# A change to a kernel

A Trainium2 kernel in Tile. Each change is traced through the code before it is run; then its result is given, and at the end why.

## The inputs

From the reference program:

~~~python
D_MODEL = 1024
BATCH = 1
SEQ = 256
DEPTH = 2
HEAD_DIM = 64
BLOCK = 128
A_Q_HEADS = 8
A_KV_HEADS = 2
A_WINDOW = 128
B_Q_HEADS = 8
B_KV_HEADS = 2
CMP_LEN = 32
CMP_STRIDE = 16
CMP_HIDDEN = 128
SLC_LEN = 64
N_SLC = 16
N_LOCAL_SLC = 2
B_WINDOW = 512
D_FF = 2816
CONV_WIDTH = 3
ROPE_THETA = 10000.0
EPS = 1e-6
TINY = 1e-30
A_WIDTH = A_Q_HEADS * HEAD_DIM
A_KV_WIDTH = A_KV_HEADS * HEAD_DIM
B_WIDTH = B_Q_HEADS * HEAD_DIM
B_KV_WIDTH = B_KV_HEADS * HEAD_DIM
N_NSA_GATES = 3 * B_Q_HEADS
IN_SIZES = (A_WIDTH, A_KV_WIDTH, A_KV_WIDTH,
            B_WIDTH, B_KV_WIDTH, B_KV_WIDTH, B_KV_WIDTH, B_KV_WIDTH, B_KV_WIDTH, B_KV_WIDTH,
            N_NSA_GATES, D_MODEL, D_MODEL)
IN_COLS = sum(IN_SIZES)
kernel_name = 'hybrid_swa_sink_nsa_convffn'
_drawn_inputs = setup_inputs
def setup_inputs(seed: int = 0) -> dict:
    key = jax.random.key(seed)
    ks = jax.random.split(key, 20)
    f32 = jnp.float32
    def nrm(k, shape, scale):
        return scale * jax.random.normal(k, shape, f32)
    x = nrm(ks[0], (BATCH, SEQ, D_MODEL), 1.0)
    positions = jnp.broadcast_to(jnp.arange(SEQ, dtype=jnp.int32)[None, :], (BATCH, SEQ))
    return {
        'x': x,
        'positions': positions,
        'attn_pre_gain': 1.0 + nrm(ks[1], (DEPTH, D_MODEL), 0.05),
        'attn_post_gain': 1.0 + nrm(ks[2], (DEPTH, D_MODEL), 0.05),
        'ffn_pre_gain': 1.0 + nrm(ks[3], (DEPTH, D_MODEL), 0.05),
        'ffn_post_gain': 1.0 + nrm(ks[4], (DEPTH, D_MODEL), 0.05),
        'w_in': nrm(ks[5], (DEPTH, D_MODEL, IN_COLS), D_MODEL ** -0.5),
        'attn_sinks': nrm(ks[6], (DEPTH, A_Q_HEADS), 1.0),
        'cmp_pos_emb': nrm(ks[7], (DEPTH, 2, CMP_LEN, HEAD_DIM), 0.1),
        'cmp_w1': nrm(ks[8], (DEPTH, 2, CMP_LEN * HEAD_DIM, CMP_HIDDEN), (CMP_LEN * HEAD_DIM) ** -0.5),
        'cmp_b1': nrm(ks[9], (DEPTH, 2, CMP_HIDDEN), 0.01),
        'cmp_w2': nrm(ks[10], (DEPTH, 2, CMP_HIDDEN, HEAD_DIM), CMP_HIDDEN ** -0.5),
        'w_branch_a': nrm(ks[11], (DEPTH, A_WIDTH, D_MODEL), A_WIDTH ** -0.5),
        'w_branch_b': nrm(ks[12], (DEPTH, B_WIDTH, D_MODEL), B_WIDTH ** -0.5),
        'w_out': nrm(ks[13], (DEPTH, D_MODEL, D_MODEL), D_MODEL ** -0.5),
        'ffn_w_up': nrm(ks[14], (DEPTH, D_MODEL, 2 * D_FF), D_MODEL ** -0.5),
        'ffn_conv_w': nrm(ks[15], (DEPTH, CONV_WIDTH, 2 * D_FF), CONV_WIDTH ** -0.5),
        'ffn_conv_b': nrm(ks[16], (DEPTH, 2 * D_FF), 0.01),
        'ffn_w_down': nrm(ks[17], (DEPTH, D_FF, D_MODEL), D_FF ** -0.5),
    }
def setup_inputs(seed=0):
    import zlib
    import numpy as np
    out = dict(_drawn_inputs(seed))
    spreads = {}
    factors = {'cmp_b1': 5.087, 'ffn_conv_b': 4.811}
    for name, (base, spread) in spreads.items():
        noise = np.random.default_rng([zlib.crc32(name.encode()), seed]).standard_normal(out[name].shape)
        drawn = base * np.exp(spread * noise) if base else spread * noise
        out[name] = __import__('jax').numpy.asarray(drawn.astype(out[name].dtype))
    for name, factor in factors.items():
        out[name] = (out[name] * factor).astype(out[name].dtype)
    return out
~~~

## The kernel

This version passes the check below. Parts that the changes do not touch are left out, as marked.

~~~python
import heapq
import math
from contextlib import ExitStack, nullcontext
import concourse.bass as bass
import concourse.tile as tile
from concourse import mybir
from concourse._compat import with_exitstack
F32 = mybir.dt.float32
F32R = mybir.dt.float32r
I32 = mybir.dt.int32
AF = mybir.ActivationFunctionType
ALU = mybir.AluOpType
AX = mybir.AxisListType
P = 128
T = 256
D = 1024
KD = D // P
DEPTH = 2
DFF = 2816
NJ = DFF // P
# ... lines 21 to 37 left out
def r32(ap):
    return ap.bitcast(F32)
IN_TILES = [(0, 512), (512, 512), (1536, 512), (2048, 280), (1024, 512), (2328, 384), (2712, 384), (3096, 512), (3608, 512)]
MANUAL = None
MANUAL0 = {mybir.EngineType.PE, mybir.EngineType.DVE, mybir.EngineType.Activation}
PLAN = {'A': (23, 24, 24, 34), 'B0': (39, 43), 'B1': (49, 53, 58, 64), 'C': 66, 'S': (56, 75)}
DL = {'qa0': 2, 'qa1': 13, 'ka': 6, 'qb0': 8, 'qr0': 8, 'qb1': 2, 'qr1': 4, 'cb0': 1, 'cb1': 3, 'ks': 1, 'kw': 6, 'pT': (3, 3, 2), 'pv': 4, 'hT': 1, 'ge': 3, 'pj': 4, 'cT': 5, 'cv': 9, 'yT': 1, 'h0': 5, 'h1': 4, 'uf': 0, 'x0': 3, 'x1': 3}
WARM = (6, 2, 3)
FIRST = [(0, 0), (1, 0), (0, 1), (1, 1), (0, 2), (1, 2), (0, 3), (1, 3)]
EARLY = {4: ("sg", 2), 6: ("sg", 2), 8: ("kB", 1)}
CMPI = (0, 0, 0, 0, 4, 6, 7, 8)
AH = (2, 2, 2, 3, 2, 2, 2, 2, 2)
TG = True
TE = False
UD = ()
OA = False
# ... lines 54 to 61 left out
):
    nc = tc.nc
    act, dve, pool, pe = nc.scalar, nc.vector, nc.gpsimd, nc.tensor
    cp = ctx.enter_context(tc.tile_pool(name="cp", bufs=1))
    wp = ctx.enter_context(tc.tile_pool(name="wp", bufs=4))
    ap_ = ctx.enter_context(tc.tile_pool(name="ap", bufs=1))
    sp = ctx.enter_context(tc.tile_pool(name="sp", bufs=4))
    ps = ctx.enter_context(tc.tile_pool(name="ps", bufs=2, space=bass.MemoryType.PSUM))
    if MANUAL:
        ctx.enter_context(tc.manual_schedule(engines=MANUAL))
# ... lines 72 to 75 left out
    def bank(tag):
        return ps.tile([P, 512], F32, tag=tag, name=nm(tag))
    def k4(dt=F32):
        return sp.tile([P, D], dt, tag="k4", bufs=3, name=nm("k4"))
# ... lines 80 to 83 left out
    def small(tag, w, bufs=4, dt=F32):
        return sp.tile([P, w], dt, tag=tag, bufs=bufs, name=nm(tag))
    def big8(tag, bufs):
        return ap_.tile([P, KD, T], F32R, tag=tag, bufs=bufs, name=nm(tag))
    def halves(ap):
        return [ap[:, 0:512], ap[:, 512:1024]]
    def copy(dst, src, scale=1.0):
        return act.activation(dst, src, AF.Copy, scale=scale)
    def sub(dst, a, b):
        return dve.tensor_tensor(dst, a, b, ALU.subtract)
# ... lines 94 to 98 left out
    def later(n, fn):
        at(clock[0] + n, fn)
# ... lines 101 to 103 left out
    def part(fn):
        fn()
        clock[0] += 1
        run_due()
# ... lines 108 to 111 left out
    class Stream:
        def __init__(self):
            self.specs, self.loaded, self.made, self.used, self.front = [], {}, {}, 0, 0
            self.room = {}
        def add(self, src, a, b, tag="w", ahead=2):
            self.specs.append((src, a, b, tag, ahead))
            return len(self.specs) - 1
        def load(self, i):
            src, a, b, tag, _ = self.specs[i]
            st = self.room.pop(i, None)
            if st is None:
                st = wp.tile([P, a, b], F32, tag="st", bufs=4, name=nm("st"))
            nc.sync.dma_start(st, src)
            self.loaded[i] = st, a, b, tag
        def early(self, i, tag, bufs):
            both = ap_.tile([P, 2, 2, 512], F32, tag=tag, bufs=bufs, name=nm("early"))
            self.room[i], self.room[i + 1] = both[:, 0], both[:, 1]
        def make(self, i=None):
            i = self.front if i is None else i
            if i < len(self.specs):
                self.high(i)()
        def high(self, i):
            if i not in self.loaded:
                self.load(i)
            st, a, b, tag = self.loaded.pop(i)
            both = None
            if tag == "w":
                hi = wp.tile([P, a, b], F32R, tag="wh", name=nm("wh"))
                lo = wp.tile([P, a, b], F32R, tag="wl", name=nm("wl"))
            elif tag in ("q8", "kB"):
                both = ap_.tile([P, 2, a, b], F32R, tag=tag, bufs=TAGS[tag], name=nm(tag))
                hi, lo = both[:, 0], both[:, 1]
            elif tag == "split":
                hi = ap_.tile([P, a, b], F32R, tag="kA", name=nm("kA"))
                lo = ap_.tile([P, a, b], F32R, tag="vbd", name=nm("vbd"))
            elif tag == "joint":
                both = wp.tile([P, a, 2, b], F32R, tag="wh", name=nm("wj"))
                hi, lo = both[:, :, 0], both[:, :, 1]
            else:
                hi = ap_.tile([P, a, b], F32R, tag=tag, bufs=TAGS[tag], name=nm(tag))
                lo = ap_.tile([P, a, b], F32R, tag=tag, bufs=TAGS[tag], name=nm(tag))
            copy(hi, st)
            def low():
                sub(lo, st, r32(hi))
                self.made[i] = (hi, lo, both)
                while self.front in self.made:
                    self.front += 1
            return low
        def next(self, a, b):
            while self.front < len(self.specs) and self.front <= self.used + self.specs[self.front][4]:
                self.make()
            assert self.specs[self.used][1:3] == (a, b), (self.used, self.specs[self.used][1:3], (a, b))
            self.used += 1
            return self.made[self.used - 1]
    TAGS = {"kB": 1, "sg": 2, "q8": 3}
    W = Stream()
    def stream_layer(l):
        off = 0
        jn = 0
        def joint(at_):
            nonlocal jn
            while jn < 8 and CMPI[jn] <= at_:
                W.add(cmp_w1[l, jn].rearrange("p (i h) -> p i h", i=4), 4, P, "joint")
                jn += 1
        for i, (c0, w) in enumerate(IN_TILES):
# ... lines 177 to 184 stand in the diff
        for wb in (w_branch_a, w_branch_b):
            v = wb[l].rearrange("(k p) n -> p k n", p=P)
            for n in range(2):
                for c in range(2):
# ... lines 189 to 199 stand in the diff
            if LAG <= j < NJ - 2:
                W.add(wd[:, j - LAG:j - LAG + 1, :], 1, D)
        for j in range(NJ - 4, NJ):
            early[l, j] = W.add(wd[:, j:j + 1, :], 1, D, {NJ - 1: "sg", NJ - 2: "kB"}.get(j, "w"))
    LAG = 2
    early = {}
    for l in range(DEPTH):
        stream_layer(l)
    X = cp.tile([P, 2, D], F32, name="X")
    xv = x[0].rearrange("(t p) d -> p t d", p=P)
    def gain_tile(which, l):
        g = ap_.tile([P, D], F32, tag="gain", bufs=2, name=nm("gain"))
# ... lines 212 to 221 left out
    for h in range(2):
        for t in range(2):
            act.dma_start(halves(X[:, t, :])[h], halves(xv[:, t, :])[h])
    for i in range(4):
        W.load(i)
    last_sq = [None]
    def table(fn):
        act.activation(small("warm", 1, 1), neg_half, fn)
    table(AF.Sin)
    def row_load(start, src):
        n = src.shape[0]
        i = 0
        while i < n:
            r = start + i
            c = min(n - i, P - r % P)
            nc.sync.dma_start(rows[r % P:r % P + c, r // P, :], src[i:i + c])
# ... lines 238 to 241 left out
    sink = cp.tile([P, DEPTH, 8], F32, name="sink")
    nc.sync.dma_start(sink, attn_sinks.partition_broadcast(P))
    for i, (tag, bufs) in EARLY.items():
        W.early(i, tag, bufs)
        W.load(i)
        W.load(i + 1)
# ... lines 248 to 257 left out
    nsink = cp.tile([P, DEPTH, 8], F32, name="nsink")
    vec = cp.tile([P, R_N], F32, name="vec")
    def load_vec(i0, i1):
        b = bank("T")
# ... lines 262 to 266 left out
    def cw(l, c, jj):
        o = R_CW + (l * 3 + c) * 44 + jj
        return vec[:, o:o + 1]
    def cb(l, jj):
        o = R_CB + l * 44 + jj
        return vec[:, o:o + 1]
    VT = [cp.tile([P, n * 64], F32R, name=f"VT{n}") for n in (17, 33)]
    for v in VT:
        pool.memset(r32(v), 0.0)
    tab = cp.tile([P, 4, 2, 64], F32, name="tab")
    def rope_tables():
        pf = small("r_pf", 2, 1)
# ... lines 279 to 281 left out
        for t in range(2):
            dve.tensor_scalar(r[:, t, :], freq, pf[:, t:t + 1], None, ALU.mult)
        dve.tensor_scalar(n, r, 1.0 / (2 * math.pi), MAGIC, ALU.mult, ALU.add)
# ... lines 285 to 288 left out
        for k in (c1, c2, c3):
            dve.scalar_tensor_tensor(r, n, -k, r, ALU.mult, ALU.add)
        dve.tensor_scalar(r, r, 3.1415925, -3.1415925, ALU.min, ALU.max)
        dve.scalar_tensor_tensor(n, r, -1.0, r, ALU.mult, ALU.max)
        dve.tensor_scalar(n, n, -1.0, math.pi / 2, ALU.mult, ALU.add)
        act.activation(s, r, AF.Sin)
        act.activation(c, n, AF.Sin)
        for i, f in ((0, -SCALE), (2, 1.0)):
            for h, g in ((0, -f), (1, f)):
                dd = slice(h * 32, h * 32 + 32)
                pool.tensor_scalar(tab[:, i, :, dd], c, f, None, ALU.mult)
                pool.tensor_scalar(tab[:, i + 1, :, dd], s, g, None, ALU.mult)
    def rstd_of(s2):
        r = small("rstd", 1, 8)
        pool.tensor_scalar(r, s2[:, 0:1], s2[:, 1:2], EPS, ALU.add, ALU.add)
        pool.tensor_tensor(r, r, neg_half, ALU.pow)
        return r
    def mean_sq(halves):
        s2 = small("s2", 2, 6)
        j = k4()
        for n, h in enumerate(halves):
            last_sq[0] = act.activation(j[:, n * 512:(n + 1) * 512], h, AF.Square, scale=1.0 / 32.0, accum_out=s2[:, n:n + 1])
        return s2
    def mm3(o, xh, xl, wh, wl, first, last):
        pe.matmul(o, xh, wh, start=first, stop=False, skip_group_check=True)
        pe.matmul(o, xh, wl, start=False, stop=False, skip_group_check=True)
        pe.matmul(o, xl, wh, start=False, stop=last, skip_group_check=True)
    def t4(src, dst_hi, dst_lo):
        b = bank("T")
        for k in range(4):
            pe.transpose(b[:, k * P:(k + 1) * P], src[:, k * P:(k + 1) * P], ident)
# ... lines 320 to 346 stand in the diff
    def first_T(t, h):
        b = bank("T")
        for k in range(4):
            pe.transpose(b[:, k * P:(k + 1) * P], X[:, t, (h * 4 + k) * P:(h * 4 + k + 1) * P], ident)
        m = k2().rearrange("p (k c) -> p k c", k=4)
        dve.tensor_tensor(m, b.rearrange("p (k c) -> p k c", k=4), gfirst[:, h * 4:h * 4 + 4, None].to_broadcast([P, 4, P]), ALU.mult)
        return m
    def first_split(t, h, m, pair):
        tk = slice(t * P, (t + 1) * P)
# ... lines 356 to 362 stand in the diff
        done = set()
        def products(t, c, bk, chs, w):
            todo = [(tt, p, k) for p in ((0, 0), (0, 1), (1, 0)) for tt in range(2) for k in range(2)] if c == 0 else \
                   [(t, p, k) for p in ((0, 0), (1, 0), (0, 1)) for k in range(2)]
            if c == 0:
                todo = todo[6 * t:6 * t + 6]
            for tt, (xp_, wp_), k in todo:
                tk = slice(tt * P, (tt + 1) * P)
                pe.matmul(bk[tt][:, :w], (xh, xl)[xp_][:, 2 * c + k, tk], chs[c][wp_][:, k, :],
                          start=(c == k == xp_ == wp_ == 0), stop=False, skip_group_check=True)
        def in_tile(i, tag, fin, tmajor=False, hooks={}):
            c0, w = IN_TILES[i]
            bk = [bank(tag) for _ in range(2)]
            chs = {}
            def go(t, c):
                if c not in chs:
                    chs[c] = W.next(2, w)
                ch = chs[c]
                tk = slice(t * P, (t + 1) * P)
                if first and i == 0 and c < 2:
                    products(t, c, bk, chs, w)
                    return
                for k in range(2):
                    kk = 2 * c + k
                    o, wh, wl = bk[t][:, :w], ch[0][:, k, :], ch[1][:, k, :]
                    if i == 2:
                        o = o.rearrange("p (y x d) -> p y x d", x=2, y=2)
                        wh, wl = [v.rearrange("p (x y d) -> p y x d", x=2, y=2) for v in (wh, wl)]
                    mm3(o, xh[:, kk, tk], xl[:, kk, tk], wh, wl, kk == 0, kk == 7)
                if c == 3:
# ... lines 393 to 400 stand in the diff
        rq = [None, None]
        last_exp = [None]
        def heads(b, c0, n):
            return b[:, c0:c0 + n * 64].rearrange("p (h d) -> p h d", h=n)
        def rope(src, t, q, h):
            cs, sn = (tab[:, 0, t], tab[:, 1, t]) if q else (tab[:, 2, t], tab[:, 3, t])
            d = k2()[:, 0:h * 64].rearrange("p (h d) -> p h d", h=h)
            e = k2()[:, 0:h * 64].rearrange("p (h d) -> p h d", h=h)
            dve.scalar_tensor_tensor(d, src, rs[t], cs[:, None, :].to_broadcast([P, h, 64]), ALU.mult, ALU.mult)
            for a, b in ((0, 32), (32, 0)):
                dve.scalar_tensor_tensor(e[:, :, a:a + 32], src[:, :, b:b + 32], rs[t],
                                         sn[:, None, a:a + 32].to_broadcast([P, h, 32]), ALU.mult, ALU.mult)
            dve.tensor_tensor(d, d, e, ALU.add)
            return d
        def stack_T(stk, dst, key, n):
            def fn():
                b = bank("T")
                for h in range(4):
                    pe.transpose(b[:, h * P:(h + 1) * P].bitcast(F32R), stk[:, h * P:(h + 1) * P], ident_r)
                copy(dst, b.rearrange("p (h c) -> p h c", h=4) if n == 0 else b.rearrange("p (g s c) -> p g s c", g=2, s=2))
                done.add(key)
            return fn
        def q_rot(qT, t, h0, src, key, delays, exp_after=None):
            d = rope(src, t, True, 4 * len(delays))
            for i, delay in enumerate(delays):
# ... lines 426 to 428 left out
                hi = copy(sv[:, :, 0, :], di)
                if exp_after is not None:
                    with tc.issue_after(hi.ins):
                        table(exp_after)
                    exp_after = None
                sub(sv[:, :, 1, :], di, r32(sv[:, :, 0, :]))
                h = h0 + 4 * i
                later(delay, stack_T(stk, qT[:, h:h + 4, t * P:(t + 1) * P], (key[0], t, h // 4), 0))
        def q_raw(qT, t, h0, src, key, delay):
            if rq[t] is None:
                rq[t] = small("rq", 1)
                pool.tensor_scalar(rq[t], rs[t], -SCALE, None, ALU.mult)
            stk = k2(F32R)
            sv = stk.rearrange("p (h a d) -> p h a d", h=4, a=2)
            copy(sv[:, :, 0, :], src, scale=rq[t])
            dve.scalar_tensor_tensor(sv[:, :, 1, :], src, rq[t], r32(sv[:, :, 0, :]), ALU.mult, ALU.subtract)
            later(delay, stack_T(stk, qT[:, h0:h0 + 4, t * P:(t + 1) * P], key, 0))
        def k_rot(t, src, dsts):
            d = rope(src, t, False, 2 * len(dsts))
            for i, (kT, key, delay) in enumerate(dsts):
# ... lines 449 to 451 left out
                copy(sv[:, :, 0], kb)
                sub(sv[:, :, 1], kb, r32(sv[:, :, 0]))
                later(delay, stack_T(stk, kT[:, :, :, t * P:(t + 1) * P], key, 1))
        def v_split(V, n, t, src, keys):
# ... lines 456 to 458 left out
            copy(vh, src, scale=rs[t])
            dve.scalar_tensor_tensor(vl, src, rs[t], r32(vh), ALU.mult, ALU.subtract)
            done.update(keys)
        qA, qB, qR = big8("q8", 3), big8("q8", 3), big8("q8", 3)
        kA = ap_.tile([P, 2, 2, T], F32R, tag="kA", name=nm("kA"))
        kB = ap_.tile([P, 2, 2, 2, T], F32R, tag="kB", name=nm("kB"))
        kS, kW = kB[:, 0], kB[:, 1]
        vA, vB = VT
        OB = [[None, None], [None, None]]
# ... lines 468 to 472 left out
        def fin_a(t, b):
# ... lines 474 to 479 left out
        def fin_c(t, b):
            q_rot(qB, t, 4, heads(b, 0, 4), ("qB", t, 1), (DL["qb1"],))
            q_raw(qR, t, 4, heads(b, 0, 4), ("qR", t, 1), DL["qr1"])
            for kd in range(2):
                kvd[t][kd] = k2()
                dv = kvd[t][kd][:, 0:256].rearrange("p (g a d) -> p g a d", g=2, a=2)
                src = heads(b, 256 + kd * 128, 2)
# ... lines 487 to 507 left out
        class Unit:
# ... lines 509 to 511 left out
            def scores(self):
                t, g, ns, nk = self.t, self.g, self.ns, self.nk
# ... lines 514 to 516 left out
                hp = 512 // w
                self.pt = (k4() if w > P else k2())[:, 0:4 * w].rearrange("p (h s c) -> p h s c", h=4, s=ns)
                self.mn, self.dn = small("mn", 4 * ns, 4), small("dn", 4 * ns, 4)
                for h0 in range(0, 4, hp):
# ... lines 521 to 527 left out
                    for h in range(hp):
                        for s in range(ns):
                            hh = h0 + h
# ... lines 531 to 537 left out
                            last_exp[0] = act.activation(self.pt[:, hh, s, :], sm[:, :nk], AF.Exp, bias=self.mn[:, i:i + 1],
                                           scale=-1.0, accum_out=self.dn[:, i:i + 1])
# ... lines 540 to 543 left out
            def probs_T(self):
                t, g, ns = self.t, self.g, self.ns
# ... lines 546 to 568 left out
            def values(self):
                t, g = self.t, self.g
                first = OB[self.br][g] is None
                if first:
                    OB[self.br][g] = bank("O")
                ov = OB[self.br][g].rearrange("p (k c) -> p k c", k=2)[:, :, t * P:(t + 1) * P]
                for s, kb, ph, pl in self.ph:
                    V = self.sets[s][1]
                    for par in range(2):
# ... lines 578 to 583 left out
                        first = False
# ... lines 585 to 666 left out
        def cmp_gelu(kd):
# ... lines 668 to 671 left out
            if kd == 0:
                hh = k1(F32R)[:, 0:64].rearrange("p (s c) -> p s c", s=2)
                copy(hh[:, 0], z3, scale=0.5)
                dve.scalar_tensor_tensor(hh[:, 1], z3, 0.5, r32(hh[:, 0]), ALU.mult, ALU.subtract)
            else:
                zv = z3.rearrange("p (g c) -> p g c", g=2)
                hh = k1(F32R).rearrange("p (s g r c) -> p s g r c", s=2, g=2, r=4)
# ... lines 679 to 709 left out
        def cmp_scores(t):
            kcs = cc["k"]
            assert all(("qR", t, i) in done for i in range(2))
            b = bank("S")
            for h in range(8):
                pe.matmul(b[:, h * 32:h * 32 + 32], qR[:, h, t * P:(t + 1) * P], kcs[:, h // 4].rearrange("p s c -> p (s c)"),
                          start=(h == 0), stop=True, skip_group_check=True)
# ... lines 717 to 720 left out
            dve.tensor_tensor(sm, bv[:, :, 0, :], mk[:, None, :].to_broadcast([P, 8, 16]), ALU.add)
            dve.tensor_tensor(sm, sm, bv[:, :, 1, :], ALU.add)
            mn, dn = small("cmn", 8, 2), small("cdn", 8, 2)
            dve.tensor_reduce(mn, sm, AX.X, ALU.min)
            dve.tensor_scalar(mn, mn, GUARD, None, ALU.min)
            dve.tensor_tensor(sm, mn[:, :, None].to_broadcast([P, 8, 16]), sm, ALU.subtract)
            last_exp[0] = act.activation(sm, sm, AF.Exp)
            dve.tensor_reduce(dn, sm, AX.X, ALU.add)
            dve.tensor_scalar(dn, dn, TINY, None, ALU.max)
            dve.tensor_tensor(dn, dn, GE[t][:, :, 0], ALU.mult)
            dve.reciprocal(dn, dn)
            dve.tensor_tensor(sm, sm, dn[:, :, None].to_broadcast([P, 8, 16]), ALU.mult)
        def cmp_probs_T():
            b = bank("T")
# ... lines 735 to 737 left out
            copy(ph, b[:, 0:256])
            sub(pl, b[:, 0:256], r32(ph))
# ... lines 740 to 755 left out
        for i, (s_, g) in enumerate(((sS, 0), (sS, 1), (sW, 0), (sW, 1))):
# ... lines 757 to 760 left out
        at(c + DL["cT"], cmp_probs_T)
        at(c + DL["cv"], cmp_values)
        for g in range(2):
            at(max(c + DL["cv"], e) + 1, lambda g=g: out_T(1, g))
        def sigmoids(n):
            with tc.issue_after(last_exp[0].ins):
                for t in range(2):
                    s = SG[t][:, n * D:(n + 1) * D]
                    act.activation(s, s, AF.Sigmoid)
        at(max(B(PLAN["S"][0]), B(max(PLAN["C"] + 1, PLAN["B1"][3])) + 1), lambda: sigmoids(0))
        at(max(B(PLAN["S"][1]), B(max(PLAN["C"] + 1, PLAN["B1"][3])) + 1), lambda: sigmoids(1))
        if first:
            with tc.manual_schedule(engines=MANUAL0):
# ... lines 774 to 780 stand in the diff
        cmp_w2_load(0)
        cmp_w2_load(1)
        in_tile(4, "mm", fin_c)
        in_tile(5, "mm", fin_gate(5))
        jn = [0]
        def joint(at_):
            while jn[0] < 8 and CMPI[jn[0]] <= at_:
                n = jn[0]
                jn[0] += 1
                if n % 4 == 3:
                    part(lambda: cmp_hidden(n))
                else:
                    cmp_hidden(n)
        in_tile(6, "mm", fin_gate(6), hooks={(t, c): [lambda p=2 * c + t: joint(p)] for t in range(2) for c in range(4)})
        joint(8)
        for i in range(7, 9):
            in_tile(i, "mm", fin_gate(i))
        gains["attn_post"] = gain_tile(attn_post_gain, l)
        yp = big8("x8", 2), big8("x8", 2)
        def branch(br):
            for n in range(2):
                ch = {}
                for t in range(2):
                    b = bank("mm" if n == 0 else "S")
                    def go(c):
                        if c not in ch:
                            ch[c] = W.next(2, 512)
                        for k in range(2):
                            kk = 2 * c + k
                            tk = slice(t * P, (t + 1) * P)
                            mm3(b, OT[br][:, kk, tk], OT[br][:, 4 + kk, tk], ch[c][0][:, k, :], ch[c][1][:, k, :], kk == 0, kk == 3)
                        if c == 1:
                            s = SG[t][:, br * D + n * 512:br * D + (n + 1) * 512]
                            dve.tensor_tensor(s, b, s, ALU.mult)
                            if br == 1:
                                ya = SG[t][:, n * 512:(n + 1) * 512]
                                dve.tensor_tensor(ya, ya, s, ALU.add)
                                tk = slice(t * P, (t + 1) * P)
                                later(DL["yT"], lambda: t4(ya, yp[0][:, n * 4:n * 4 + 4, tk], yp[1][:, n * 4:n * 4 + 4, tk]))
                    for c in range(2):
                        part(lambda: go(c))
# ... lines 822 to 831 stand in the diff
                ch[k] = W.next(1, D)
            w = ch[k]
# ... lines 834 to 862 stand in the diff
            gains["attn_pre"] = gain_tile(attn_pre_gain, l + 1)
        banks = {}
        def down_bank(t):
# ... lines 866 to 875 stand in the diff
        up_bank, up_w, gs, wdn = {}, {}, {}, {}
        def up(j, half, c0, c1):
            if j not in up_bank:
                up_bank[j] = bank("T" if j % 4 < 2 else "mm")
            if (j, half) not in up_w:
                up_w[j, half] = W.next(8, P)
            wh, wl, _ = up_w[j, half]
            o = up_bank[j][:, half * T + c0:half * T + c1]
            for k in range(8):
                pe.matmul(o, wh[:, k, :], hh[:, k, c0:c1], start=(k == 0), stop=False, skip_group_check=True)
                pe.matmul(o, wh[:, k, :], hl[:, k, c0:c1], start=False, stop=False, skip_group_check=True)
                pe.matmul(o, wl[:, k, :], hh[:, k, c0:c1], start=False, stop=(k == 7), skip_group_check=True)
        ga = {}
        def act_gate(j, half):
            if half == 0:
                ca = ga[j] = conv(up_bank[j], j, 0)
                act.activation(ca, ca, AF.Gelu_apprx_tanh)
                return
            ca = ga.pop(j)
            cv = conv(up_bank.pop(j), 22 + j, 1)
            dve.tensor_tensor(ca, ca, cv, ALU.mult)
            gh, gl = k1(F32R), k1(F32R)
            copy(gh, ca)
            sub(gl, ca, r32(gh))
            gs[j] = (gh, gl)
        def down(j, t, ns=(0, 1)):
            if j not in wdn:
                wdn[j] = W.next(1, D)
            wh, wl, _ = wdn[j]
            gh, gl = gs[j]
            bk = down_bank(t)
            tk = slice(t * P, (t + 1) * P)
            for n in ns:
                nn = slice(n * 512, (n + 1) * 512)
                mm3(bk[n], gh[:, tk], gl[:, tk], wh[:, 0, nn], wl[:, 0, nn], j == 0, j == NJ - 1)
        ub = {t: bank("mm") for t in range(2)}
        uw = {}
        def up_first(t, c):
# ... lines 914 to 931 stand in the diff
                    up_bank[j] = bank("T")
                for half in range(2):
                    pe.transpose(up_bank[j][:, half * T + t * P:half * T + (t + 1) * P],
                                 us[:, half * 256 + j * P:half * 256 + (j + 1) * P], ident)
            if t == 1:
                for j in range(2):
                    for half in range(2):
                        act_gate(j, half)
# ... lines 940 to 945 stand in the diff
            for half in range(2):
# ... lines 947 to 1002 stand in the diff
        row_load(R_CW, ffn_conv_w.rearrange("l c (j p) -> (l c j) p", p=P))
        row_load(R_CB, ffn_conv_b.rearrange("l (j p) -> (l j) p", p=P))
    gfirst = small("gfirst", KD, 1)
    def start():
        z = k2(F32R)
        dve.memset(r32(z), 0.0)
        zb = bank("S")
        def warm(n):
            for _ in range(n):
                pe.matmul(zb, z[:, 0:P], z, start=True, stop=True, skip_group_check=True)
        warm(WARM[0])
        gb = bank("T")
# ... lines 1015 to 1017 left out
        lw0 = W.high(0)
        low0 = first_split(0, 0, m0, xp)
        warm(WARM[1])
        low1 = first_split(1, 0, first_T(1, 0), xp)
# ... lines 1022 to 1025 left out
        W.make(1)
        def second():
            m0, m1 = first_T(0, 1), first_T(1, 1)
            lw = W.high(2)
            lows = [first_split(t, 1, m, xp) for t, m in ((0, m0), (1, m1))]
            lw()
            for f in lows:
                f()
        def rest():
            for t in range(2):
                rs[t] = rstd_of(mean_sq(halves(X[:, t, :])))
            dve.tensor_scalar(nsink, sink, -1.0, None, ALU.mult)
            rope_tables()
            table(AF.Exp)
        steps = {2: [second], 4: [lambda: W.make(3)], 5: [rest]}
        return {FIRST[i]: fns for i, fns in steps.items()}
# ... lines 1042 to 1051 stand in the diff
        'w_branch_a', 'w_branch_b', 'w_out', 'ffn_w_up', 'ffn_conv_w', 'ffn_conv_b', 'ffn_w_down']
_OUTS = [((1, 256, 1024), 'float32')]
def _constants():
    import numpy as np
    c = np.zeros((P, C_W), np.float32)
    c[:, C_ID:C_ID + P] = np.eye(P, dtype=np.float32)
    q = np.arange(P)[:, None]
    k = np.arange(P)[None, :]
    causal = np.where(k > q, BIG, 0.0)
    c[:, C_CAUSAL + P:C_CAUSAL + 256] = causal
    c[:, C_BAND:C_BAND + P] = np.where(k > q, 0.0, BIG)
# ... lines 1063 to 1070 left out
def _layout_w_in(w):
    import numpy as np
    w = np.asarray(w).reshape(DEPTH, 4, 2, P, -1)
    return np.concatenate([w[..., c0:c0 + n].transpose(0, 1, 3, 2, 4).reshape(DEPTH, -1) for c0, n in IN_TILES], axis=1)
def _layout_cmp_w1(w):
    import numpy as np
    return np.asarray(w).reshape(DEPTH, 8, 4, P, P).transpose(0, 1, 3, 2, 4).reshape(DEPTH, 8, P, 4 * P)
def _layout_ffn_w_up(w):
    import numpy as np
    w = np.asarray(w).reshape(DEPTH, KD, P, 2, NJ, P)
    first = w[:, :, :, :, :2].reshape(DEPTH, 4, 2, P, 512).transpose(0, 1, 3, 2, 4).reshape(DEPTH, 4, P, D)
    rest = w[:, :, :, :, 2:].transpose(0, 4, 3, 2, 1, 5).reshape(DEPTH, 2 * NJ - 4, P, D)
    return np.concatenate([first, rest], axis=1)
_LAYOUTS = {"w_in": _layout_w_in, "cmp_w1": _layout_cmp_w1, "ffn_w_up": _layout_ffn_w_up}
# ... lines 1085 to 1088 left out
def kernel(**inputs):
# ... lines 1090 to 1096 left out
    for name in _INS + ["consts"]:
        a = _np.ascontiguousarray(_array(name, inputs))
        arrays[f"in_{name}_dram"] = a
        args.append(nc.dram_tensor(f"in_{name}_dram", a.shape, _mybir.dt.from_np(a.dtype), kind="ExternalInput").ap())
    for i, (shape, dtype) in enumerate(_OUTS):
        dt = _mybir.dt.from_np(_np.dtype(dtype))
        args.append(nc.dram_tensor(f"out_{i}_dram", shape, dt, kind="ExternalOutput").ap())
# ... lines 1104 to 1108 left out
~~~

## The check

Each version is built for the chip and then run in the instruction-level simulator with its race detector on. The run must end, and the outputs must be finite and agree with the reference within bounds. A version can fail by a data race, a semaphore race, a deadlock, NaN or inf, wrong values, a read of memory that it has not written, or a refusal by the build. The simulator fills memory that was never written with NaN and refuses most reads of bytes that still belong to an earlier tile. Tile gives a tile its slot at its first write; tiles of one tag take their slots in the order in which the code first writes them, while other ready work may be reordered; a deadlock over slots is found when the kernel is built.

## Change 1, to the kernel above

~~~diff
--- before.py
+++ after.py
@@ -177,8 +177,11 @@
             for c in range(4):
                 if i == 6:
                     joint(2 * c)
-                W.add(w_in[l, off:off + 2 * P * w].rearrange("(p k n) -> p k n", p=P, k=2), 2, w,
-                      ahead=0 if i == 1 and c < 2 or i == 0 else AH[i])
+                at_home = {0: "q8", 1: "split"}.get(c, "w") if i == 0 and l else "w"
+                n = W.add(w_in[l, off:off + 2 * P * w].rearrange("(p k n) -> p k n", p=P, k=2), 2, w, at_home,
+                          ahead=0 if i == 1 and c < 2 or i == 0 else AH[i])
+                if i == 0:
+                    early[l, "in", c] = n
                 off += 2 * P * w
             if i == 6:
                 joint(8)
@@ -189,11 +192,11 @@
                     W.add(v[:, 2 * c:2 * c + 2, n * 512:(n + 1) * 512], 2, 512)
         wo = w_out[l].rearrange("(k p) n -> p k n", p=P)
         for k in range(8):
-            W.add(wo[:, k:k + 1, :], 1, D, {2: "kB", 5: "split", 6: "sg", 7: "sg"}.get(k, "w"))
+            W.add(wo[:, k:k + 1, :], 1, D, {2: "kB", 5: "split", 6: "sg", 7: "q8"}.get(k, "w"), ahead=2 if k < 3 else 0)
         wd = ffn_w_down[l].rearrange("(j p) n -> p j n", p=P)
         wu = ffn_w_up[l]
         for c in range(4):
-            W.add(wu[c].rearrange("p (k n) -> p k n", k=2), 2, 512, "q8" if c == 0 else "w", ahead=0)
+            W.add(wu[c].rearrange("p (k n) -> p k n", k=2), 2, 512, "kB" if c == 0 else "w", ahead=0)
         for j in range(2, NJ):
             for half in range(2):
                 W.add(wu[2 * j + half].rearrange("p (k n) -> p k n", k=8), 8, P, ahead=0 if j < 3 else 2)
@@ -320,27 +323,25 @@
         bv = b.rearrange("p (k c) -> p k c", k=4)
         copy(dst_hi, bv)
         sub(dst_lo, bv, r32(dst_hi))
-    def t8(src, pair, t):
-        tk = slice(t * P, (t + 1) * P)
-        for h in range(2):
-            t4(src[:, h * 512:(h + 1) * 512], pair[0][:, h * 4:h * 4 + 4, tk], pair[1][:, h * 4:h * 4 + 4, tk])
-    def behind(ins):
-        return nullcontext() if ins is None else tc.issue_after(ins.ins)
-    def post_norm(t, banks, gain, follow=None, after=None):
-        s2 = mean_sq(banks)
+    def norm_a(banks, gain):
+        s2 = small("s2", 2, 6)
+        j = k4()
         g = [k2(), k2()]
-        with behind(after):
-            for n in range(2):
-                dve.tensor_tensor(g[n], banks[n], gain[:, n * 512:(n + 1) * 512], ALU.mult)
-        r = rstd_of(s2)
-        last = None
         for n in range(2):
-            xs = X[:, t, n * 512:(n + 1) * 512]
-            with behind(last):
-                dve.scalar_tensor_tensor(xs, g[n], r, xs, ALU.mult, ALU.add)
-            if follow:
-                last = follow(n)
-        return last
+            c = slice(n * 512, (n + 1) * 512)
+            act.activation(j[:, c], banks[n], AF.Square, scale=1.0 / 32.0, accum_out=s2[:, n:n + 1])
+            dve.tensor_tensor(g[n], banks[n], gain[:, c], ALU.mult)
+        return g, rstd_of(s2)
+    def norm_b(t, n, g, r):
+        xs = X[:, t, n * 512:(n + 1) * 512]
+        dve.scalar_tensor_tensor(xs, g[n], r, xs, ALU.mult, ALU.add)
+    def post_norm(t, banks, gain, follow):
+        g, r = norm_a(banks, gain)
+        for n in range(2):
+            norm_b(t, n, g, r)
+            follow(n)
+    def t4_of(src, pair, t, h):
+        t4(src[:, h * 512:(h + 1) * 512], pair[0][:, h * 4:h * 4 + 4, t * P:(t + 1) * P], pair[1][:, h * 4:h * 4 + 4, t * P:(t + 1) * P])
     def gained(xg, t, gain, n):
         c = slice(n * 512, (n + 1) * 512)
         return dve.tensor_tensor(xg[:, c], X[:, t, c], gain[n], ALU.mult)
@@ -356,7 +357,7 @@
         ho = pair[0][:, h * 4:h * 4 + 4, tk]
         copy(ho, m)
         return lambda: sub(pair[1][:, h * 4:h * 4 + 4, tk], m, r32(ho))
-    def attn_layer(l, xp, rs, gains, first):
+    def attn_layer(l, xp, rs, gains, first, order, last_T):
         xh, xl = xp
         base = clock[0]
         SG = [ap_.tile([P, QKV], F32, tag="sg", bufs=2, name=nm("SG")) for _ in range(2)]
@@ -393,8 +394,8 @@
                     fin(t, bk[t])
                 if tmajor and t == 1 and c < 2:
                     W.make()
-            order = FIRST if first and i == 0 else [(t, c) for t in range(2) for c in range(4)] if tmajor else [(t, c) for c in range(4) for t in range(2)]
-            for t, c in order:
+            todo = FIRST if first and i == 0 else [(t, c) for t in range(2) for c in range(4)] if tmajor else [(t, c) for c in range(4) for t in range(2)]
+            for t, c in todo:
                 for fn in hooks.get((t, c), ()):
                     fn()
                 part(lambda: go(t, c))
@@ -774,7 +775,7 @@
                 hooks = start()
                 in_tile(0, "mm", fin_a, hooks=hooks)
         else:
-            in_tile(0, "mm", fin_a, tmajor=True)
+            in_tile(0, "mm", fin_a, tmajor=True, hooks={(0, 3): [last_T[0]], (1, 0): [last_T[1]], (1, 1): [order.close]})
         in_tile(1, "S", fin_b)
         in_tile(2, "mm", fin_d)
         in_tile(3, "mm", fin_gate(3))
@@ -822,10 +823,9 @@
         branch(0)
         branch(1)
         return yp
-    def out_layer(l, yp, gains):
+    def out_layer(l, yp, gains, order):
         gains["ffn_pre"] = gain_tile(ffn_pre_gain, l)
         res = [[bank("O"), bank("O")], [bank("S"), bank("S")]]
-        hp = big8("q8", 3), big8("q8", 3)
         ch = {}
         def go(t, k):
             if k not in ch:
@@ -834,29 +834,57 @@
             tk = slice(t * P, (t + 1) * P)
             for n in range(2):
                 nn = slice(n * 512, (n + 1) * 512)
-                mm3(res[t][n], yp[0][:, k, tk], yp[1][:, k, tk], w[0][:, 0, nn], w[1][:, 0, nn], k == 0, k == 7)
-            if k == 7:
-                after(t)
-        def after(t):
-            gf = gains["ffn_pre"]
-            post_norm(t, res[t], gains["attn_post"])
-            xg = k4()
-            s2 = mean_sq(halves(X[:, t, :]))
-            if TG and t == 1:
-                with tc.issue_after(last_sq[0].ins):
-                    table(AF.Gelu_apprx_tanh)
-            r = rstd_of(s2)
+                mm3(res[t][n], yp[0][:, k, tk], yp[1][:, k, tk], w[0][:, 0, nn], w[1][:, 0, nn],
+                    k == seq[t][0], k == seq[t][-1])
+        def product(t, ks):
+            for k in ks:
+                part(lambda: go(t, k))
+        def scaled(t, r):
             for n in range(2):
                 c = slice(n * 512, (n + 1) * 512)
-                dve.scalar_tensor_tensor(xg[:, c], X[:, t, c], r, gf[:, c], ALU.mult, ALU.mult)
-            later(DL["h0"] if t == 0 else DL["h1"], lambda: t8(xg, hp, t))
-        for t in range(2):
-            for k in range(8):
-                part(lambda: go(t, k))
-                if t == 1 and k in (0, 2, 5, 7):
-                    W.make()
-        return hp
-    def ffn_layer(l, hp, gains, last):
+                dve.scalar_tensor_tensor(xg[t][:, c], X[:, t, c], r, gf[:, c], ALU.mult, ALU.mult)
+        seq = list(range(8)), [2, 0, 1, 3, 4, 5, 6, 7]
+        gf, gp = gains["ffn_pre"], gains["attn_post"]
+        xg = {}
+        first = W.used
+        product(0, [0])
+        order.enter_context(tc.manual_schedule(engines=MANUAL0))
+        for k in range(1, 8):
+            if k < 6:
+                W.make(first + k + 2)
+            product(0, [k])
+        hp = big8("q8", 3), big8("q8", 3)
+        g, r = norm_a(res[0], gp)
+        product(1, seq[1][:1])
+        low = W.high(first + 8)
+        for n in range(2):
+            norm_b(0, n, g, r)
+        r = rstd_of(mean_sq(halves(X[:, 0, :])))
+        low()
+        xg[0] = k4()
+        low = W.high(first + 9)
+        scaled(0, r)
+        low()
+        product(1, seq[1][1:5])
+        t4_of(xg[0], hp, 0, 0)
+        product(1, seq[1][5:6])
+        t4_of(xg[0], hp, 0, 1)
+        W.make(first + 10)
+        W.make(first + 11)
+        product(1, seq[1][6:])
+        g, r = norm_a(res[1], gp)
+        low = W.high(first + 12)
+        for n in range(2):
+            norm_b(1, n, g, r)
+        low()
+        s2 = mean_sq(halves(X[:, 1, :]))
+        if TG:
+            table(AF.Gelu_apprx_tanh)
+        r = rstd_of(s2)
+        xg[1] = k4()
+        scaled(1, r)
+        return hp, [lambda: t4_of(xg[1], hp, 1, 0), lambda: t4_of(xg[1], hp, 1, 1)]
+    def ffn_layer(l, hp, gains, last, order, last_T):
         hh, hl = hp
         gains["ffn_post"] = gain_tile(ffn_post_gain, l)
         if not last:
@@ -866,10 +894,13 @@
             if t not in banks:
                 banks[t] = [bank("S" if t == 0 else "O") for _ in range(2)]
             return banks[t]
-        def conv(b, jj, half):
+        lows = []
+        def conv(b, jj, half, then=None):
             c = k1()
             u = b[:, half * T:(half + 1) * T]
             act.activation(c, u, AF.Identity, bias=cb(l, jj), scale=cw(l, 2, jj))
+            if then:
+                then()
             dve.scalar_tensor_tensor(c[:, 1:T], u[:, 0:T - 1], cw(l, 1, jj), c[:, 1:T], ALU.mult, ALU.add)
             dve.scalar_tensor_tensor(c[:, 2:T], u[:, 0:T - 2], cw(l, 0, jj), c[:, 2:T], ALU.mult, ALU.add)
             return c
@@ -914,18 +945,22 @@
             if c not in uw:
                 uw[c] = W.next(2, 512)
             tk = slice(t * P, (t + 1) * P)
-            for k in range(2):
-                kk = 2 * c + k
-                mm3(ub[t], hh[:, kk, tk], hl[:, kk, tk], uw[c][0][:, k, :], uw[c][1][:, k, :], kk == 0, kk == 7)
+            for a, b in ((0, 0), (0, 1), (1, 0)):
+                for k in range(2):
+                    kk = 2 * c + k
+                    pe.matmul(ub[t], hp[a][:, kk, tk], uw[c][b][:, k, :], start=(kk == a == b == 0), stop=(kk == 7 and a == 1), skip_group_check=True)
             if c == 3:
                 us = k2()
                 if t in UD:
                     dve.tensor_copy(us, ub[t])
                 else:
                     copy(us, ub[t])
-                later(DL["uf"] + t, lambda: up_first_T(t, us))
-            if t == 1:
-                W.make()
+                if t == 0:
+                    last_T[0]()
+                    up_first_T(0, us)
+                    last_T[1]()
+                else:
+                    later(DL["uf"] + t, lambda: up_first_T(t, us))
         def up_first_T(t, us):
             for j in range(2):
                 if j not in up_bank:
@@ -940,6 +975,8 @@
         for t in range(2):
             for c in range(4):
                 part(lambda: up_first(t, c))
+                if (t, c) == (1, 0):
+                    order.close()
         for j in range(2, NJ - 1):
             for half in range(2):
                 part(lambda: up(j, half, 0, T))
@@ -947,56 +984,62 @@
                 act_gate(j, half)
             if j in (NJ - 8, NJ - 6):
                 W.make(early[l, NJ - 1 if j == NJ - 6 else NJ - 2])
+            if not last and j in (NJ - 7, NJ - 5):
+                W.make(early[l + 1, "in", 1 if j == NJ - 5 else 0])
             if j < NJ - 2:
                 for t in range(2):
                     part(lambda: down(j - LAG, t))
         j = NJ - 1
+        order.enter_context(tc.manual_schedule(engines=MANUAL0))
         part(lambda: up(j, 0, 0, T))
-        ca = conv(up_bank[j], j, 0)
+        ca = conv(up_bank.pop(j), j, 0)
+        act.activation(ca, ca, AF.Gelu_apprx_tanh)
+        up_bank[j] = bank("mm")
         part(lambda: up(j, 1, 0, T))
-        cv = conv(up_bank.pop(j), 22 + j, 1)
-        act.activation(ca, ca, AF.Gelu_apprx_tanh)
+        nxt = None if last else [early[l + 1, "in", c] for c in range(4)]
+        cv = conv(up_bank.pop(j), 22 + j, 1, None if last else lambda: lows.append(W.high(nxt[2])))
         dve.tensor_tensor(ca, ca, cv, ALU.mult)
         gh, gl = k1(F32R), k1(F32R)
-        ends = copy(gh, ca), sub(gl, ca, r32(gh))
+        copy(gh, ca)
+        sub(gl, ca, r32(gh))
         gs[j] = (gh, gl)
-        def make_behind():
-            with tc.issue_after(ends[0].ins), tc.issue_after(ends[1].ins):
-                W.make()
-        order = [(j, t) for t in range(2) for j in range(NJ - 4, NJ)]
         rs = [None, None]
-        order_ = [None]
-        xp = None if last else (big8("x8", 2), big8("x8", 2))
-        def after(t):
-            if last:
+        js = range(NJ - 4, NJ)
+        def downs(t, js, ns=(0, 1)):
+            for j in js:
+                part(lambda: down(j, t, ns))
+        if last:
+            def after(t):
                 ov = out[0].rearrange("(t p) d -> p t d", p=P)[:, t, :]
-                post_norm(t, banks[t], gains["ffn_post"], lambda n: nc.sync.dma_start(halves(ov)[n], halves(X[:, t, :])[n]) and None)
-                return
-            xg = k4()
-            order_[0] = post_norm(t, banks[t], gains["ffn_post"], lambda n: gained(xg, t, halves(gains["attn_pre"]), n), order_[0] if OA else None)
+                post_norm(t, banks[t], gains["ffn_post"], lambda n: nc.sync.dma_start(halves(ov)[n], halves(X[:, t, :])[n]))
+            order.close()
+            downs(0, js)
+            after(0)
+            downs(1, js[:2])
+            for n in range(2):
+                downs(1, js[2:], (n,))
+            after(1)
+            return None, rs, []
+        lows.append(W.high(nxt[3]))
+        for f in lows:
+            f()
+        xp = big8("x8", 2), big8("x8", 2)
+        xg = [None, None]
+        def update(t, g, r):
+            xg[t] = k4()
+            for n in range(2):
+                norm_b(t, n, g, r)
+                gained(xg[t], t, halves(gains["attn_pre"]), n)
             rs[t] = rstd_of(mean_sq(halves(X[:, t, :])))
-            if TE and t == 1:
-                with tc.issue_after(last_sq[0].ins):
-                    table(AF.Exp)
-            later(DL["x0"] if t == 0 else DL["x1"], lambda: t8(xg, xp, t))
-        if last:
-            for j, t in order[:6]:
-                part(lambda: down(j, t))
-                if (j, t) == (NJ - 1, 0):
-                    after(t)
-            rest = order[6:]
-            for n in range(2):
-                for j, t in rest:
-                    part(lambda: down(j, t, (n,)))
-            after(1)
-            return xp, rs
-        for i, (j, t) in enumerate(order):
-            part(lambda: down(j, t))
-            if j == NJ - 1:
-                after(t)
-            if i in (1, 2, 5, 7):
-                make_behind()
-        return xp, rs
+        downs(0, js)
+        update(0, *norm_a(banks[0], gains["ffn_post"]))
+        downs(1, js[:3])
+        t4_of(xg[0], xp, 0, 0)
+        downs(1, js[3:])
+        g, r = norm_a(banks[1], gains["ffn_post"])
+        t4_of(xg[0], xp, 0, 1)
+        update(1, g, r)
+        return xp, rs, [lambda: t4_of(xg[1], xp, 1, 0), lambda: t4_of(xg[1], xp, 1, 1)]
     rs = [None, None]
     xp = big8("x8", 2), big8("x8", 2)
     def more_rows():
@@ -1042,10 +1085,12 @@
     more_rows()
     later(20, lambda: load_vec(0, 4))
     gains = {}
+    order = ExitStack()
+    last_T = []
     for l in range(DEPTH):
-        yp = attn_layer(l, xp, rs, gains, l == 0)
-        hp = out_layer(l, yp, gains)
-        xp, rs = ffn_layer(l, hp, gains, l == DEPTH - 1)
+        yp = attn_layer(l, xp, rs, gains, l == 0, order, last_T)
+        hp, last_T = out_layer(l, yp, gains, order)
+        xp, rs, last_T = ffn_layer(l, hp, gains, l == DEPTH - 1, order, last_T)
     idle(50)
 _INS = ['x', 'positions', 'attn_pre_gain', 'attn_post_gain', 'ffn_pre_gain', 'ffn_post_gain',
         'w_in', 'attn_sinks', 'cmp_pos_emb', 'cmp_w1', 'cmp_b1', 'cmp_w2',
~~~

### Trace

1. Inventory, in diff order.
- `stream_layer`: layer 1's first `w_in` chunks go to tags `q8` and `split` (`kA`, `vbd`), with their indices stored in `early`. `w_out` 7 moves from `sg` to `q8`. `w_out` 3 to 7 get ahead 0. `wu[0]` moves from `q8` to `kB`.
- Norm helpers: `norm_a`, `norm_b` and `t4_of` replace `t8` and `behind`.
- `attn_layer`: takes `order` and `last_T`. Hooks on tile 0 of layer 1 run the two last transposes and close the manual schedule.
- `out_layer`: explicit sequence. Token tile 1 starts with k=2, under a manual schedule of PE, DVE and Activation. `hp` is requested later, and the last two transposes are returned as closures.
- `conv`: optional `then`.
- `up_first`: products reordered. At t=0, c=3 it issues `last_T[0]`, `up_first_T(0, us)`, `last_T[1]`. The `W.make()` calls at t=1 are gone.
- FFN tail: manual schedule, a fresh `mm` bank for the second half of the last j, early `w_in` chunks, and closures for the last transposes.
- Driver: `order` and `last_T` are created and passed along.

2. Stream indices in `out_layer`. Let F be `first = W.used`. During `branch(1)` the last `W.next` runs with used = F-1, so with ahead 2 both F and F+1 are made by its end. `product(0, [0])` then makes F+2 (`kB`). Spec F+3 has ahead 0, so the loop ends there. For k=1 to 5, `W.make(first + k + 2)` makes F+3 to F+7, and k=6 and 7 make nothing. At k=7 `used` becomes F+8. F+8 to F+11 are the four `wu` chunks and F+12 is (j=2, half 0). The shapes in the assertion of `next`, (1, 1024) and then (2, 512), agree.

3. Do the `wh` slots hold? `w_out` 0, 1, 3 and 4 occupy all four. `W.high(first + 9)` is written before `product(1, seq[1][1:5])`, so the Activation copy waits for the release of `w_out` 0. That release needs PE's product with t=1, k=0. PE's next work after t=1, k=2 is exactly that product. It reads `yp` and weights already made, and nothing from that copy. Activation waits on PE and PE does not wait on Activation, so there is no cycle. F+10 and F+11 come after k=0, 1, 3, 4 and 5, and F+12 takes the fourth slot. This closes.

4. Does `wu[0]` find `kB` free? `w_out` 2 is last read by `product(1, seq[1][:1])` with seq[1][0] = 2, written before `low = W.high(first + 8)`. Its sizes are 2·2·512·4 = 8192 bytes against 2·1·1024·4 = 8192. The start flag follows `k == seq[t][0]` and the stop flag is k=7, so each bank of token tile 1 is started once, at k=2. This closes.

5. `q8` has three slots. `w_out` 7 is first written at k=5 of token tile 0, after the attention reads of `qA`, `qB` and `qR`. `hp` takes the other two at `t4_of(xg[0], hp, 0, 0)`. Layer 1's chunk 0 takes `w_out` 7's slot at j = NJ-7 = 15, long after product (1, 7). The next `qA` can take an `hp` slot. This closes.

6. `up_first` order of sums: `start=(kk == a == b == 0)` holds once per bank, at c=0. The stop at kk=7, a=1 includes the last matmul. Both halves of each chunk use `hp[a]` and `uw[c][b]`, covering hi·hi, hi·lo and lo·hi. The values are right.

7. PSUM tags around `up_first`. `bank(tag)` allocates [P, 512] F32, one 2 KiB bank, with the pool's `bufs=2`. The tags `mm`, `S`, `O` and `T` at two each make 8 banks, which the Trainium skill's PSUM page gives as the whole memory per partition. `T` therefore has two slots.

8. By-hand run at t=0, c=3.
- `copy(us, ub[0])` fills `us`.
- `last_T[0]()` is `t4_of(xg[1], hp, 1, 0)`. `t4` opens with `b = bank("T")`, four transposes write it, then `copy` and `sub` read it. It frees after `sub`.
- `up_first_T(0, us)`: for j=0 and 1, `up_bank[j] = bank("T")`. Both are first written here, at columns `half * T + 0`. Both `T` slots are now taken.
- `last_T[1]()` is `t4_of(xg[1], hp, 1, 1)`. It needs a third `T` tile, so its first transpose must wait for the release of `up_bank[0]` or `up_bank[1]`.

9. When is either released? A tile's release depends on all of its accessors. `up_bank[0]` and `up_bank[1]` are next written by `up_first_T(1, us)`, at columns `half * T + P`, and then read by `act_gate(j, half)` under `if t == 1`. The `us` of t=1 is copied from `ub[1]` after c=3 of t=1. So both banks stay held until all of `ub[1]` is computed.

10. Does `ub[1]` need `last_T[1]`? `up_first(1, 2)` and `up_first(1, 3)` read `hp[a][:, kk, tk]` with kk = 4 to 7 and tk = 128:256. The only writer of those bytes in this layer is `t4_of(xg[1], hp, 1, 1)`: `pair[0][:, 4:8, 128:256]` by `copy` and `pair[1]` by `sub`. Both read the very `T` bank that has no slot. The cycle is:
 - transposes of `last_T[1]` wait for a `T` slot;
 - the `T` slot waits for `up_first_T(1)` and `act_gate`;
 - those wait for `ub[1]`;
 - `ub[1]` waits for `hp[:, 4:8, 128:256]`;
 - that waits for the transposes of `last_T[1]`.

11. Could another order escape it? Tiles of one tag are first written in code order, so `last_T[1]`'s bank cannot go ahead of `up_bank[0]` and `up_bank[1]`. PE is also still in program order, because `order.close()` comes after part (1, 0). Closing it there does not remove the data dependence. The old code issued `t8(xg, hp, 1)` by `later(DL["h1"], ...)` with delay 4. That fired after part (0, 2), before the t=0 `up_first_T`, so both of its `T` banks were released first. The interleaving is new.

12. Is the same shape present at the layer boundary? There `last_T[0]` and `last_T[1]` are hooks at (0, 3) and (1, 0) of tile 0. Each `T` bank is released by its own `copy` and `sub`, and `fin_a`'s stacks use short-lived `T` banks. No two `T` tiles are held across them, so this place closes.

13. FFN tail: `up_bank.pop(j)` for j=21 (21 % 4 = 1, tag `T`) is finished before a new `mm` bank takes half 1. Both `mm` banks serve short-lived uses by then. `conv(..., then)` places a `W.high(nxt[2])` copy between Activation and DVE work. Nothing here is met before step 10.

14. Weighing. The only fault found is the slot cycle on `T` in `up_first`. It depends on no timing: two `T` slots, two long-held tiles, and a third whose output those two await. It is forecast to surface at build time as a deadlock over slots, before any value is compared.

Verdict before the run: it deadlocks (chance of passing: 4 in 100).

### Result

The version deadlocked.

~~~text
DeadlockException: Deadlock detected!
Tile wh_643_2578 (needed by I-2580, InstActivation from kernel.py::91) is waiting for a slot of tag 'wh' of pool 'wp' (bufs=4); all of that tag's slots are held by wh_599_2335, wh_604_2387, wh_607_2393, wh_615_2422.
Tile T_630_2485 (needed by I-2486, InstMatmult from kernel.py::322) is waiting for a slot of tag 'T' of pool 'ps' (bufs=2); all of that tag's slots are held by T_628_2479, T_629_2482.
Tile st_663_2655 (needed by I-2656, InstDMACopy from kernel.py::124) is waiting for a slot of tag 'st' of pool 'wp' (bufs=4); all of that tag's slots are held by st_642_2576, st_645_2582, st_648_2588, st_655_2632.
Tile gain_1446_6312 (needed by I-6313, InstDMACopy from kernel.py::215) is waiting for a slot of tag 'gain' of pool 'ap' (bufs=2); all of that tag's slots are held by gain_622_2440, gain_623_2442.
If the tiles on a line above must be live at the same time, raise bufs= for their tag or give some of them another tag.
  line 1149, in kernel: with _tile.TileContext(nc) as tc:
~~~

## Trying a fix

Steps 8 to 10 found this fault: `T_630_2485`, wanted by I-2486, is the bank of `last_T[1]`, and `T_628_2479` and `T_629_2482` are `up_bank[0]` and `up_bank[1]`. The repair must write both last banks before those two; reordering the calls does that.

~~~diff
--- before.py
+++ after.py
@@ -958,6 +958,6 @@
                 if t == 0:
                     last_T[0]()
+                    last_T[1]()
                     up_first_T(0, us)
-                    last_T[1]()
                 else:
                     later(DL["uf"] + t, lambda: up_first_T(t, us))
~~~

Both closures now use `T` banks that their own `copy` and `sub` free, and only then do `up_bank[0]` and `up_bank[1]` take the two slots. `hp` is complete before token tile 1 needs it, so the waits for `wh`, `st` and `gain` should clear too. The patch adds no tile. What remains is a fault hidden behind this one, in the manually ordered FFN tail or the layer boundary; recounting `wh`, `q8` and `x8` there shows none. Chance of passing: 84 in 100.

The patched version passed the check.

The run confirms the order of `T` tiles in layer 0 and that no second fault which the check can find stood behind it; the patched version was not run on a chip. The patch cures the fault for the check. It gives up only the interleaving of `up_first_T(0, us)` between the two closures. The "must" of the try is too strict: taking the bank of `last_T[1]` from another tag that has a free slot at that point would break the cycle as well, untested.

## Why change 1 failed

The rule that decides the case comes from the code and the message: a tile asked for between the first write and the release of tiles that hold every slot of its tag must not be what those tiles wait for. Before the change, one `t8` call issued both halves of the last transposes ahead of `up_first_T(0, us)`, so no long-held `T` tile stood between them.

The `wh`, `st` and `gain` lines are likely consequences, and the pass bears that out.

On a chip. The build stops while the instructions are being ordered, so no program exists and nothing reaches a chip.

On a chip. The build stops while the instructions are being ordered, so no program exists and nothing reaches a chip.

The trace in hindsight. The forecast was right, by the real cause. Steps 8 to 10 decided it, and they hold.

Step 11 rests partly on left-out lines in "That fired after part (0, 2), before the t=0 `up_first_T`". `DL["h1"]` is 4 and the call stood inside `go(1, 7)`, before that part advances the clock. `run_due` is called after a part's increment, so counted from that call the clock stands at +1 after part (1, 7) and at +4 after part (0, 2). The part count agrees with the step; only that the left-out `at` and `run_due` fire on equality is not printed.

The first result settles the `T` cycle. The tail and the layer boundary, steps 12 and 13, are settled only by the patched version's pass; step 12 also rested on left-out `fin_a` lines.

To carry over. When a change puts the first write of a tile between the first writes and the release of other tiles of its tag, count the tag's slots. If those tiles hold all of them, check whether their release needs what is computed from the new tile.
